# A change to a kernel

A Trainium2 kernel in raw Bass. Each change is traced through the code before it is run; then its result is given, and at the end why.

## The inputs

From the reference program:

~~~python
D_MODEL = 1024
BATCH = 1
SEQ = 512
DEPTH = 1
MEM_LEN = 256
CONV_W = 512
CONV_WIDTH = 3
ATT_HEADS = 8
ATT_DH = 64
ATT_W = ATT_HEADS * ATT_DH
MOBA_BLOCK = 256
MOBA_TOPK = 3
Q_CHUNK = 16
MEM_HEADS = 4
MEM_DH = 128
MEM_W = MEM_HEADS * MEM_DH
NUM_BUCKETS = 32
MAX_EXACT = NUM_BUCKETS // 2
MAX_DISTANCE = 1024
D_FF = 2816
FFN_CONV_WIDTH = 3
N_BRANCHES = 3
RMS_EPS = 1e-6
NEG = -1e30
IN_SPLITS = [CONV_W, CONV_W, CONV_W, ATT_W, ATT_W, ATT_W, MEM_W, D_MODEL, D_MODEL, D_MODEL]
IN_COLS = sum(IN_SPLITS)
IN_OFFSETS = list(np.cumsum(IN_SPLITS)[:-1])
HG_HEADS = 4
HG_DK = 128
HG_DV = 128
HG_WIDTH = HG_HEADS * HG_DV
SA_HEADS = 4
SA_DH = 64
SA_WIDTH = SA_HEADS * SA_DH
MEM_DH_2 = 64
MEM_WIDTH = MEM_HEADS * MEM_DH_2
MIX_WIDTH = HG_WIDTH + SA_WIDTH + MEM_WIDTH
IDX_HEADS = 8
IDX_DH = 64
TOPK_MAX = 256
N_MEM = 256
D_FF_2 = -(-8 * D_MODEL // (3 * 256)) * 256
CHUNK = 64
Q_BLOCK = 128
EPS = 1e-6
IN_WIDTH = sum(IN_SIZES)
f32 = jnp.float32
def setup_inputs(seed=0):
    out = dict(first_inputs(seed))
    for name, value in second_inputs(seed + 1).items():
        if name != "x":
            out[name + "_2"] = value
    return out
def setup_inputs(seed=0):
    import zlib
    import numpy as np
    out = dict(_drawn_inputs(seed))
    spreads = {}
    factors = {'g_mem': 7.573,
     'b_gate': 8.0,
     'ffn_conv_b': 5.857,
     'norm_mix_2': 6.531,
     'norm_mem_2': 41.967,
     'norm_ffn_2': 16.492,
     'hg_out_gain_2': 21.643,
     'sa_q_gain_2': 141.559,
     'sa_k_gain_2': 97.483,
     'mem_q_gain_2': 37.76,
     'mem_k_gain_2': 46.289}
    for name, (base, spread) in spreads.items():
        noise = np.random.default_rng([zlib.crc32(name.encode()), seed]).standard_normal(out[name].shape)
        drawn = base * np.exp(spread * noise) if base else spread * noise
        out[name] = __import__('jax').numpy.asarray(drawn.astype(out[name].dtype))
    for name, factor in factors.items():
        out[name] = (out[name] * factor).astype(out[name].dtype)
    return out
~~~

## The kernel

This version passes the check below. Parts that the changes do not touch are left out, as marked.

~~~python
import math
from contextlib import ExitStack
import numpy as np
import concourse.bass as bass
from concourse import mybir
F32 = mybir.dt.float32
F32R = mybir.dt.float32r
U8 = mybir.dt.uint8
ACT = mybir.ActivationFunctionType
ALU = mybir.AluOpType
AX = mybir.AxisListType
P = 128
D = 1024
KT = D // P
S = 512
TT = S // P
M = 256
MT = M // P
SLOT = 2048
COLS = SLOT // KT
DFF = 2816
FT = DFF // P
HEADS, DH = 8, 64
MHEADS, MDH = 4, 128
NB, NB_EXACT, NB_DIST = 32, 16, 1024
HG, HDK = 4, 128
SAH = 4
# ... lines 28 to 64 left out
PIECES = (0, 2, 4, KT)
# ... lines 66 to 72 left out
LOWS = [("mem", KT), ("x", KT), ("turn_mem", 4), ("turn_att", 4), ("conv", 4), ("merged", KT), ("mem_k2", KT),
        ("ffn", KT),
        ("mem_2", KT), ("x_2", KT), ("turn_mix", KT), ("ffn_2", KT)]
# ... lines 76 to 93 left out
class Slot:
    def __init__(self, bank, before, ready, load, per=0, ready_per=0):
        self.bank, self.before, self.ready, self.load = bank, before, ready, load
        self.per, self.ready_per = per, ready_per
def plan_banks():
    used, told = [0] * 8, [0] * 8
    slot = {}
    def use(key, bank, load=None):
        if load is None:
            told[bank] += 1
        slot[key] = Slot(bank, used[bank], told[bank] if load is None else load + 1, load)
        used[bank] += 1
    def tiles(name, n, banks=(0, 1, 2, 3), first=None, per=1):
        for t in range(n):
            last = first is not None and t % per == per - 1
            use((name, t), banks[t % len(banks)], first + t // per if last else None)
# ... lines 110 to 128 left out
    def attention(kind, n):
        for s in range(n):
            w = UNIT0[kind] + s
            use(("S", w), S_BANKS_2[s % 3] if kind == "mem_2" else S_BANKS[s % 4])
            use(("T", w), T_BANK)
            use(("O", w), O_BANK)
    tiles("mem_k", 4, first=0, per=2)
    tiles("mem_v", 4, (4, 5, 2, 3), first=2, per=2)
    use(("spread", "mem"), 6)
    tiles("qm", 4, first=FIRST["qm"], per=2)
    use(("spread", "x"), 6)
    tiles("bias", 2, (4, 5))
    attention("mem", MHEADS * TT)
    tiles("v", 8, (2, 3), first=FIRST["v"], per=4)
    tiles("turn_mem", 4)
    tiles("q", 4, first=FIRST["q"], per=2)
    tiles("k", 4, first=FIRST["k"], per=2)
    attention("att", HEADS * TT)
    tiles("cc", 4, (2, 3), first=FIRST["cc"], per=2)
    tiles("cv", 4, (2, 3), first=FIRST["cv"], per=2)
    tiles("cb", 4, (2, 3), first=FIRST["cb"], per=2)
# ... lines 150 to 152 left out
    tiles("w_out", KT, first=FIRST["w_out"], per=2)
# ... lines 154 to 157 left out
    tiles("up_second", 4, first=FIRST["up"] + 2, per=2)
# ... lines 159 to 161 left out
    tiles("mem_v2", 2, first=FIRST["mem_v2"], per=2)
# ... lines 163 to 170 left out
    tiles("hf", 4, first=FIRST["hf"], per=2)
    tiles("hq", 4, first=FIRST["hq"], per=2)
# ... lines 173 to 179 left out
    attention("mem_2", 2 * SAH * TT)
    tiles("hi", 8, (2, 3), first=FIRST["hi"], per=4)
    tiles("hg", 8, (2, 3), first=FIRST["hg"], per=4)
# ... lines 183 to 186 left out
    tiles("w_out_2", KT, (4, 5, 0, 1), first=FIRST["w_out_2"], per=2)
# ... lines 188 to 192 left out
class Chain:
    def __init__(self, engine, sem):
        self.engine, self.sem, self.n, self.add = engine, sem, 0, 0
# ... lines 196 to 199 left out
    def enter(self, i, per):
        self.start, self.per, self.add = self.n, per, i * per
    def leave(self, times):
        assert self.n - self.start == self.per, (self.n - self.start, self.per)
        self.n += self.per * (times - 1)
        self.add = 0
def build(nc, A, out):
    slot = plan_banks()
    ctx = ExitStack()
    with ctx:
        base = (nc.sbuf_base + 63) // 64 * 64
        K = 1024
        def at(name, offset, shape, dt=F32):
            return nc.alloc_sbuf_tensor_at(name, [P, *shape], dt, offset=base + offset)
# ... lines 214 to 216 left out
        raw = [at(f"raw{s}", (48 + 8 * s) * K, [SLOT]) for s in range(2)]
        w_hi = [at(f"w_hi{s}", (64 + 8 * s) * K, [SLOT], F32R) for s in range(2)]
        w_lo = [at(f"w_lo{s}", (80 + 8 * s) * K, [SLOT], F32R) for s in range(2)]
# ... lines 220 to 223 left out
        ssq_mem = at("ssq_mem", 102 * K, [M])
# ... lines 225 to 228 left out
        st = at("st", small + 3840, [6, 16])
        mx = at("mx", small + 4224, [8, 4])
        q_root = at("q_root", small + 1280, [2, 2, 16])
        AR = small + 4352
        rms = at("rms", AR + 96 * K, [S])
        for s, own_at in enumerate((40, 56, 44, 0)):
            w_hi.append(at(f"w_hi_own{s}", AR + own_at * K, [SLOT], F32R))
# ... lines 236 to 242 stand in the diff
        x_tok = at("x_tok", AR + 32 * K, [TT, D])
        qm = at("qm", AR + 48 * K, [4, S])
        mk = at("mk", AR + 56 * K, [4, M])
        mv = at("mv", AR + 60 * K, [MT, S])
        q = at("q", AR + 48 * K, [4, S])
        k = at("k", AR + 56 * K, [4, S])
        v = at("v", AR + 64 * K, [TT, S])
# ... lines 250 to 252 left out
        rms_mem = at("rms_mem", AR + 92 * K, [M])
# ... lines 254 to 269 left out
        mem2T = at("mem2T", 32 * K, [KT, M])
        mn2_hi = at("mn2_hi", 40 * K, [KT, M], F32R)
        mn2_lo = at("mn2_lo", AR + 88 * K, [KT, M], F32R)
        mix = at("mix", AR, [TT, D])
        g_tok = [at("g_tok0", AR + 64 * K, [TT, COLS]), at("g_tok1", AR + 26 * K, [TT, COLS])]
        abs_z = at("abs_z", AR + 16 * K, [HG * S])
        km_tok = at("km_tok", AR + 24 * K, [MT, M])
        km_sq = at("km_sq", AR + 40 * K, [MT, M])
        kmT = [at("kmT_even", AR + 26 * K, [2, M]), at("kmT_odd", AR + 24 * K, [2, M])]
        vm = at("vm", AR + 28 * K, [MT, M])
# ... lines 280 to 288 left out
        tok = [at(f"tok{c}", AR + (40 - 20 * c) * K, [TT, M]) for c in range(2)]
        tok_sq = at("tok_sq", AR + 44 * K, [TT, M])
# ... lines 291 to 295 left out
        sv = at("sv", AR + 68 * K, [TT, M])
# ... lines 297 to 303 left out
        th = [at(f"th{s}", AR + (24 + s) * K, [COLS]) for s in range(2)]
# ... lines 305 to 307 left out
        row_m = [at(f"row_m{s}", AR + (40 + s) * K, [M]) for s in range(NLP)]
        row_2 = [at(f"row_2{s}", AR + (72 + 2 * s) * K, [S]) for s in range(NLP)]
        pT_2 = [at(f"pT_2{s}", AR + (46 + 50 * s) * K, [TT, P]) for s in range(2)]
        assert base + AR + 98 * K <= nc.sbuf_usable_end, (base, AR, nc.sbuf_usable_end)
        bank = [ctx.enter_context(nc.psum_tensor(f"bank{b}", [P, 512], F32)) for b in range(8)]
        def sem(name):
            return ctx.enter_context(nc.semaphore(name))
        raw_full = [sem(f"raw_full{s}") for s in range(2)]
        hi_ready = sem("hi_ready")
        lo_ready = sem("lo_ready")
# ... lines 318 to 325 stand in the diff
        x_in = [sem("x_in0"), sem("x_in1")]
        vec_in, const_in, onehot_in = (sem(x_) for x_ in ("vec_in", "const_in", "onehot_in"))
        mem2_in, mask_in = sem("mem2_in"), sem("mask_in")
        set_up = sem("set_up")
        act_step, dve_step = sem("act_step"), sem("dve_step")
        squared = sem("squared")
        summed = sem("summed")
# ... lines 333 to 366 left out
        def turn(key, i=None):
            return slot[key].before if i is None else slot[key].before + slot[key].per * i
        def completion(key, i=None):
            s_ = slot[key]
            value = s_.ready if i is None else s_.ready + s_.ready_per * i
            return (bank_ready[s_.bank] if s_.load is None else w_used), value
# ... lines 373 to 375 left out
        def _(sp):
            def load(n):
                sp.dma_start(raw[n % 2][:, :], A["weights"][n, :, :]).then_inc(raw_full[n % 2], 16)
            def stream(first, last):
                if first % 2:
                    sp.wait_ge(lo_ready, first - 1)
                    load(first)
                    first += 1
                turns = (last - first) // 2
                with sp.Fori(0, turns) as i:
                    for c in range(2):
                        sp.wait_ge(lo_ready, first + c - 1 + 2 * i)
                        sp.dma_start(raw[c][:, :], A["weights"][bass.ds(first + c + 2 * i, 1), :, :]
                                     .rearrange("n p c -> p (n c)")).then_inc(raw_full[c], 16)
                if (last - first) % 2:
                    sp.wait_ge(lo_ready, last - 2)
                    load(last - 1)
            def toeplitz(pair):
                if pair >= 2:
                    sp.wait_ge(neg_max, UNIT0["att"] + 2 * TT * (pair - 1))
                src = A["bias_scratch"]
                for j in range(2):
# ... lines 398 to 424 stand in the diff
            x_half(1)
            sp.wait_ge(lo_ready, 3)
            load(4)
            sp.dma_start(x_tok[:, :, :], A["x_tok"].rearrange("(t p) d -> p t d", p=P)).then_inc(x_tok_in, 16)
            stream(5, FIRST["v"] + 2)
            sp.wait_ge(bank_free[slot["bias", 1].bank], turn(("bias", 1)) + 1)
            sp.dma_start(A["bias_scratch"], bias_row[0:HEADS, :]).then_inc(bias_saved, 16)
            sp.wait_ge(bias_saved, 16)
            toeplitz(0)
            toeplitz(1)
            stream(FIRST["v"] + 2, FIRST["cb"])
            toeplitz(2)
            stream(FIRST["cb"], FIRST["branch"])
# ... lines 438 to 447 stand in the diff
            sp.dma_start(causal[:, :], A["causal"]).then_inc(mask_in, 16)
            stream(FIRST["idx"] + 1, NLOADS)
            for j in range(KT):
                sp.wait_ge(bank_free[j % 4], turn(("down_2", j % 4), j // 4) + 1)
                sp.dma_start(out.rearrange("(k p) t -> k p t", p=P)[j, :, :], x[:, j, :]).then_inc(stored, 16)
            sp.wait_ge(stored, 16 * KT)
        @block.gpsimd
# ... lines 455 to 483 left out
        def _(act):
            link = Chain(act, act_step)
            n = {"sq": 0, "heads": 0, "x": 0}
            def ready(key, i=None):
                act.wait_ge(*completion(key, i))
            def frees(key, ins):
                ins.then_inc(bank_free[slot[key].bank], 1)
            def round_w(m, i=None, per=0):
# ... lines 492 to 502 stand in the diff
                if n["sq"] >= 2:
                    act.wait_ge(summed, n["sq"] - 1)
                nc.scalar.activation(square[n["sq"] % 2][:, 0:src.shape[-1]], src, ACT.Square).then_inc(squared, 1)
                n["sq"] += 1
            def root(width, sem_in, value):
                act.wait_ge(sem_in, value)
                nc.scalar.activation(st[:, 1, 0:width], st[:, 0, 0:width], ACT.Sqrt).then_inc(root_ready, 1)
            def norm_root(name, tokens):
                root(tokens // P, bank_free[7], turn(("sum", name)) + 1)
            def raised(hi, src, gain, j):
                nc.scalar.activation(hi, src, ACT.Copy, scale=vcol(gain, j)).then_inc(rounded, 1)
            def keep_rms(name, dst, tokens=S):
                ready(("spread", name))
                frees(("spread", name), nc.scalar.activation(dst[:, 0:tokens], B(("spread", name))[:, 0:tokens],
                                                             ACT.Copy))
            def tokens_out(name, dst, first=0, count=TT):
                for t in range(first, first + count):
                    ready((name, t))
                    frees((name, t), nc.scalar.activation(dst(t), B((name, t))[:, 0:COLS], ACT.Copy,
                                                          scale=st[:, 5, t % TT:t % TT + 1]))
            def turned(name, tiles, dst, scale=1.0):
                for j in tiles:
                    ready((name, j))
                    nc.scalar.activation(dst(j), B((name, j))[:, :], ACT.Copy, scale=scale).then_inc(rounded, 1)
            def attention(kind, count, between=None):
                rb, tb = (row, pT) if kind in ("mem", "att") else (row_2, pT_2)
                for s in range(count + LAG):
                    if s >= LAG:
                        w = UNIT0[kind] + s - LAG
                        keys = UNITS[w][3]
                        ready(("T", w))
                        if w >= 2:
                            ready(("O", w - 2))
                        frees(("T", w), nc.scalar.activation(
                            tb[w % 2][:, 0:keys // P, :], B(("T", w))[:, 0:keys].rearrange("p (c t) -> p c t", t=P),
                            ACT.Copy))
                    if s < count:
# ... lines 540 to 543 left out
                        if kind == "mem_2":
                            rb = row_m if unit == "mem_2" else row_2
                        src = rb[w % NLP][:, 0:keys]
                        if unit in ("mem", "mem_2"):
                            src = B(("S", w))[:, 0:keys]
                            if w >= NLP:
                                ready(("T", w - NLP))
                        scale = MDH ** -0.5 if kind == "mem" else 1.0
                        if kind == "mem_2":
                            scale = q_root[:, int(unit == "mem_2"), 0, SAH * i + h:SAH * i + h + 1]
# ... lines 554 to 557 left out
            def head_squares(src, dst):
                nc.scalar.activation(dst, src, ACT.Square).then_inc(heads_sq, 1)
            def head_root(width):
                n["heads"] += 1
                root(width, heads_ms, n["heads"])
            def wait_own(key):
                act.wait_ge(bank_free[slot[key].bank], turn(key) + 1)
            act.wait_ge(set_up, 1)
# ... lines 566 to 589 stand in the diff
                raised(h_hi[:, j, :], x[:, j, :], "g_pre_mix", j)
                if j == 3:
                    round_w(3)
                if j == 4:
                    keep_rms("mem", rms_mem, M)
            round_w(4)
            act.wait_ge(x_tok_in, 16)
            token_squares(x_tok, TT, 10)
            act.wait_ge(rms_col, 1)
            for m in range(2):
                for t in (2 * m, 2 * m + 1):
                    ready(("mem_v", t))
                    frees(("mem_v", t), nc.scalar.activation(mv[:, t % 2, m * COLS:(m + 1) * COLS],
                                                             B(("mem_v", t))[:, 0:COLS], ACT.Copy,
                                                             scale=st[:, 5, 8 + t % 2:9 + t % 2]))
            root(TT, mean_ready, 2)
            round_w(FIRST["qm"] + 1)
            keep_rms("x", rms)
            round_w(FIRST["qm"] + 2)
            for t in range(2):
                ready(("bias", t))
                frees(("bias", t), nc.scalar.activation(bias_row[0:HEADS, t * 512:(t + 1) * 512],
                                                        B(("bias", t))[0:HEADS, :], ACT.Copy))
            def value_tiles(s):
                if s % 2 == 0 and 2 <= s <= 16:
                    tokens_out("v", lambda t: v[:, t % 4, t // 4 * COLS:(t // 4 + 1) * COLS], first=s // 2 - 1, count=1)
                if s == 8:
                    round_w(FIRST["q"])
            round_w(FIRST["v"] + 1)
            attention("mem", MHEADS * TT, value_tiles)
            act.wait_ge(bias_saved, 16)
            turned("turn_mem", range(4), lambda j: br_hi[:, 8 + j, :])
            for m in range(5):
                round_w(FIRST["q"] + m + 1)
            def conv_loads(s):
                if s in CONV_STEPS:
                    round_w(FIRST["cc"] + 2 + CONV_STEPS.index(s))
            attention("att", HEADS * TT, conv_loads)
            turned("turn_att", range(4), lambda j: br_hi[:, 4 + j, :])
            for t in range(4):
                wait_own(("cb", t))
                nc.scalar.activation(br_hi[:, t, :], cy[:, t, :], ACT.Copy).then_inc(rounded, 1)
            def merged_hi(j):
                act.wait_ge(merge_add, 4 + 16 + j + 1)
                nc.scalar.activation(br_hi[:, j, :], merged[:, j, :], ACT.Copy).then_inc(rounded, 1)
            def gates(i, last=False):
                for half in range(2):
                    for m in range(3):
                        round_w(FIRST["branch"] + 3 * half + m + 1, i, 6)
                        for t in range(2 * m, 2 * m + 2) if m < 2 else ():
                            c = 8 * half + t
                            act.wait_ge(bank_free[slot["branch", c].bank], turn(("branch", c), i) + 1)
                            nc.scalar.activation(gate[:, t, :], gate[:, t, :], ACT.Sigmoid,
                                                 bias=vec[:, bass.ds(8 * i + (VEC["b_gate"] + 4 * half + t), 1)]
                                                 ).then_inc(gated, 1)
                        if last and half and m == 1:
# ... lines 646 to 652 left out
            for m in range(4):
                round_w((FIRST["w_out"] + m + 1) if m < 3 else FIRST["up"] + 1)
                if m == 2:
                    round_w(FIRST["mem_k2"])
                for j in (2 * m, 2 * m + 1):
                    if j == 5:
                        round_w(FIRST["up"])
                    ready(("w_out", j))
                    squares(B(("w_out", j))[:, :])
                    frees(("w_out", j), nc.scalar.activation(mixed[:, j, :], B(("w_out", j))[:, :], ACT.Copy))
                    if m == 1:
                        act.wait_ge(mem2_in, 16)
                        for c in range(4 * (j % 2), 4 * (j % 2) + 4):
                            raised(mn2_hi[:, c, :], mem2T[:, c, :], "norm_mem_2", c)
            def next_input(gain, j):
                n["x"] += 1
                act.wait_ge(x_ready, n["x"])
                raised(h_hi[:, j, :], x[:, j, :], gain, j)
                squares(x[:, j, :])
            norm_root("mix", S)
            for j in range(KT):
                next_input("g_pre_ffn", j)
                if j == 4:
                    round_w(FIRST["up"] + 2)
            norm_root("ffn", S)
            round_w(FIRST["up"] + 3)
            keep_rms("ffn", rms)
            def up_turn(name, it, i=None):
                for m in range(2):
                    if i is not None:
                        round_w(FIRST["up"] + m + 6, i, 2)
                    elif it:
                        round_w(FIRST["up"] + m + 4)
# ... lines 686 to 699 left out
                for c in range(2):
                    act.wait_ge(prod, 2 * it + (c + 1))
                    nc.scalar.activation(a_hi[:, bass.ds(1024 * it + 512 * c, 512)], y[2 + c][:, :], ACT.Copy
# ... lines 703 to 707 left out
            act.wait_ge(mem2_in, 32)
            for g in range(4):
                for m in range(3):
                    if 3 * g + m + 2 <= 12:
                        round_w(FIRST["down"] + 3 * g + m + 2)
                    if m:
                        j = 2 * g + m - 1
                        raised(mn2_hi[:, j, :], mem2T[:, j, :], "norm_mem_2", j)
                        squares(mem2T[:, j, :])
                for c in range(2) if g == 3 else ():
                    round_w(FIRST["iq"] + c)
                for j in (2 * g, 2 * g + 1):
                    ready(("down", j % 4), j // 4)
                    squares(B(("down", j % 4))[:, :])
                    frees(("down", j % 4), nc.scalar.activation(down[:, j * S:(j + 1) * S], B(("down", j % 4))[:, :],
                                                                ACT.Copy))
            norm_root("down", S + M)
            round_w(FIRST["idx"])
            act.wait_ge(rms_col, 3)
            def memory_out(key, t, bank_cols, dst, last):
                ready(key)
                ins = nc.scalar.activation(dst[:, t, :], B(key)[:, bank_cols], ACT.Copy,
# ... lines 730 to 732 left out
            for t in range(MT):
                memory_out(("mem_k2", 0), t, slice(t * M, (t + 1) * M), km_tok, t == MT - 1)
            for j in range(2):
                next_input("norm_mix_2", j)
            for t in range(MT):
                memory_out(("mem_v2", t), t, slice(0, M), vm, True)
# ... lines 739 to 746 left out
            frees(("iwT", 0), nc.scalar.activation(iwT[0:IDXH, :], B(("iwT", 0))[0:IDXH, :], ACT.Copy))
            ready(("iw", 0))
            act.wait_ge(rms_col, 4)
            for t in range(TT):
                ins = nc.scalar.activation(iw[:, t, :], B(("iw", 0))[:, t * IDXH:(t + 1) * IDXH], ACT.Copy,
                                           scale=st[:, 5, 4 + t:5 + t])
            frees(("iw", 0), ins)
            round_w(FIRST["hf"])
            for odd in range(2):
                rows_ = slice(64 * odd, 64 * odd + 64)
                for f in range(2):
                    ready(("turn_km", f))
                    ins = nc.scalar.activation(kmT[odd][rows_, f, :], B(("turn_km", f))[rows_, 0:M], ACT.Copy,
# ... lines 760 to 798 left out
            for lv in range(LEVELS):
                half = 1 << lv
# ... lines 801 to 884 left out
            def up_2_turn(name, i=None):
# ... lines 886 to 891 left out
                if i is not None:
                    round_w(FIRST["up_2"] + 5, i, 2)
                else:
                    round_w(FIRST["up_2"] + 3)
                for c in range(2):
                    act.wait_ge(prod, FT + 2 * it + (c + 1))
                    nc.scalar.activation(a_hi[:, bass.ds(1024 * it + 512 * c, 512)], y[2 + c][:, :], ACT.Copy
# ... lines 899 to 902 left out
            for m in range(2, 12):
                round_w(FIRST["down_2"] + m)
        @block.vector
        def _(dve):
# ... lines 907 to 914 left out
            def split_w(m, i=None, per=0):
                if i is None and m >= NLOADS:
                    return
                dve.wait_ge(hi_ready, m + 1 if i is None else m + 1 + per * i)
                nc.vector.tensor_tensor(w_lo[PLACE[m]][:, :], raw[m % 2][:, :], w_hi[PLACE[m]][:, :].bitcast(F32),
                                        ALU.subtract).then_inc(lo_ready, 1)
            def split_part(m, part):
                if part == 0:
                    dve.wait_ge(hi_ready, m + 1)
                cut = slice(part * SLOT // 2, (part + 1) * SLOT // 2)
                ins = nc.vector.tensor_tensor(w_lo[PLACE[m]][:, cut], raw[m % 2][:, cut],
                                              w_hi[PLACE[m]][:, cut].bitcast(F32), ALU.subtract)
                if part == 1:
                    ins.then_inc(lo_ready, 1)
# ... lines 929 to 967 left out
            def low_part(lo, src, hi, key=None):
                n["low"] += 1
                dve.wait_ge(rounded, n["low"])
                nc.vector.tensor_tensor(lo, src, hi.bitcast(F32), ALU.subtract).then_inc(split, 1)
# ... lines 972 to 974 left out
            def low_gained(lo, src, gain, hi, j):
                n["low"] += 1
                dve.wait_ge(rounded, n["low"])
                nc.vector.scalar_tensor_tensor(out=lo, in0=src, scalar=vcol(gain, j), in1=hi.bitcast(F32),
                                               op0=ALU.mult, op1=ALU.subtract).then_inc(split, 1)
            def residual(name, src, gain, next_gain, tiles, between=None):
                spread = B(("spread", name))[:, :]
                ready(("spread", name))
                for j in tiles:
# ... lines 984 to 991 left out
                    if j > 1:
                        low_gained(h_lo[:, j - 1, :], x[:, j - 1, :], next_gain, h_hi[:, j - 1, :], j - 1)
                        add_squares(False)
                    if j == 0:
                        low_gained(h_lo[:, j, :], x[:, j, :], next_gain, h_hi[:, j, :], j)
# ... lines 997 to 999 left out
                if j == KT - 1:
                    low_gained(h_lo[:, j, :], x[:, j, :], next_gain, h_hi[:, j, :], j)
                    add_squares(False)
            def times_rms(name, loads, dst, scale=None):
                for m in range(loads):
                    split_w(FIRST[name] + m + 1)
# ... lines 1006 to 1016 left out
            def attention(kind, count, bias_of, dst, between=None):
                rb = row if kind in ("mem", "att") else row_2
                for s in range(count + LAG + 1):
                    if s < count:
# ... lines 1021 to 1025 left out
                        if kind == "mem_2":
                            scale = q_root[:, int(UNITS[w][0] == "mem_2"), 1, SAH * i + h:SAH * i + h + 1]
                        if UNITS[w][0] in ("mem", "mem_2"):
                            link(nc.vector.reduce_max(mx[:, w % 8, 0:1], S_, AX.X))
                            if kind == "mem":
                                scale = -MDH ** -0.5
                        else:
                            if w >= NLP:
                                ready(("T", w - NLP))
# ... lines 1035 to 1040 left out
                    if s >= LAG + 1:
# ... lines 1042 to 1046 left out
                        d = dst(h, i) if kind != "mem_2" else dst(h, i, UNITS[w][0])
# ... lines 1048 to 1054 left out
            def token_norm(tokens, first, keep):
                count = tokens // P
                dve.wait_ge(tok_sums, 1 + keep_of.index(keep))
                nc.vector.tensor_scalar(st[:, 0, 0:count], st[:, 4, first:first + count], 1.0 / D, EPS, ALU.mult, ALU.add
                                        ).then_inc(mean_ready, 1)
                dve.wait_ge(mean_ready, 1 + keep_of.index(keep))
                inverse_root(count)
                nc.vector.tensor_copy(st[:, 5, keep:keep + count], st[:, 2, 0:count]).then_inc(rms_col, 1)
# ... lines 1063 to 1083 stand in the diff
                    split_w(3)
                if j in (4, 6):
                    for t in (2, 3) if j == 4 else (0, 1):
                        dve.wait_ge(bank_free[6], turn(("spread", "mem")) + 1)
                        ready(("mem_k", t))
                        frees(("mem_k", t), nc.vector.tensor_tensor(mk[:, t, :], B(("mem_k", t))[:, 0:M],
                                                                    rms_mem[:, :], ALU.mult))
            split_w(4)
            token_norm(S, 10, 0)
            split_w(5)
            wait_free(("spread", "x"))
            for t in range(4):
                ready(("qm", t))
                normal("qm", t, qm[:, t, :])
                if t == 1:
                    split_w(6)
            split_w(FIRST["v"] + 1)
            attention("mem", MHEADS * TT, None, lambda h, i: o_tok[:, i, h * MDH:(h + 1) * MDH],
# ... lines 1102 to 1104 left out
            for m in range(2):
                split_w(FIRST["k"] + m + 1)
# ... lines 1107 to 1111 left out
            split_w(FIRST["cc"] + 1)
# ... lines 1113 to 1116 left out
            def conv_branch(s):
                for part_ in range(2):
                    if s - part_ in CONV_STEPS:
                        split_part(FIRST["cc"] + 2 + CONV_STEPS.index(s - part_), part_)
                if s - 1 in CONV_TILE[4:8]:
                    t = CONV_TILE.index(s - 1) - 4
# ... lines 1123 to 1129 left out
                part_, t = divmod(CONV_TILE.index(s), 4)
# ... lines 1131 to 1150 left out
            def merges(i, last=False):
                for half in range(2):
                    for m in range(3):
                        split_w(FIRST["branch"] + 3 * half + m + 1, i, 6)
                        for t in range(2 * m, 2 * m + 2) if m < 2 else ():
                            dve.wait_ge(merge_add, 1 + 4 * half + t + 8 * i)
                            ready(("branch", 8 * half + t), i)
                            normal("branch", 8 * half + t, gate[:, t, :])
                    for t in range(4):
                        c = 8 * half + 4 + t
                        dve.wait_ge(gated, 4 * half + t + 1 + 8 * i)
# ... lines 1162 to 1165 left out
                        dve.wait_ge(merge_add, 4 + 4 * half + t + 8 * i)
                        nc.vector.tensor_tensor(merged[:, 4 * half + t, :], merged[:, 4 * half + t, :],
                                                part[t % 2][:, :], ALU.add).then_inc(merge_add, 1)
                        if last and half:
# ... lines 1170 to 1176 left out
            for m in range(4):
                split_w((FIRST["w_out"] + m + 1) if m < 3 else FIRST["up"] + 1)
                if m == 2:
                    split_w(FIRST["mem_k2"])
                for j in (2 * m, 2 * m + 1):
                    if j == 5:
                        split_w(FIRST["up"])
                    add_squares(j == 0)
                    if m == 1:
                        for c in range(4 * (j % 2), 4 * (j % 2) + 4):
                            low_gained(mn2_lo[:, c, :], mem2T[:, c, :], "norm_mem_2", mn2_hi[:, c, :], c)
# ... lines 1188 to 1193 left out
            split_w(FIRST["up"] + 2)
            norm_scale("ffn", S)
            split_w(FIRST["up"] + 3)
# ... lines 1197 to 1199 left out
            def up_turn(name, it, i=None):
                for m in range(2):
                    if i is not None:
                        split_w(FIRST["up"] + m + 6, i, 2)
                    elif it:
                        split_w(FIRST["up"] + m + 4)
# ... lines 1206 to 1223 left out
                for c in range(2):
                    dve.wait_ge(a_up, 2 * it + (c + 1))
                    nc.vector.tensor_tensor(a_lo[:, bass.ds(1024 * it + 512 * c, 512)], y[2 + c][:, :],
                                            a_hi[:, bass.ds(1024 * it + 512 * c, 512)].bitcast(F32), ALU.subtract
# ... lines 1228 to 1235 left out
            for g in range(4):
                for m in range(3):
                    if 3 * g + m + 2 <= 12:
                        split_w(FIRST["down"] + 3 * g + m + 2)
                    if m:
                        j = 2 * g + m - 1
                        low_gained(mn2_lo[:, j, :], mem2T[:, j, :], "norm_mem_2", mn2_hi[:, j, :], j)
                        add_squares(j == 0, M, ssq_mem)
                for c in range(2) if g == 3 else ():
                    split_w(FIRST["iq"] + c)
                for j in (2 * g, 2 * g + 1):
                    add_squares(j == 0)
            norm_scale("down", S, extra=M)
# ... lines 1249 to 1253 left out
            split_w(FIRST["idx"])
# ... lines 1255 to 1315 left out
            for m in range(2):
                if m == 0:
# ... lines 1318 to 1321 left out
                    nc.vector.scalar_tensor_tensor(out=lf[:, :], in0=lf[:, :], scalar=0.0, in1=abs_z[:, :],
                                                   op0=ALU.min, op1=ALU.subtract).then_inc(log_used, 1)
# ... lines 1324 to 1350 left out
            for lv in range(LEVELS):
                half = 1 << lv
# ... lines 1353 to 1358 left out
                nc.vector.tensor_tensor(pairs(sfx)[:, :, 0, :], pairs(sfx)[:, :, 0, :],
                                        pairs(lf)[:, :, 1, half - 1:half].to_broadcast([P, blocks, half]),
                                        ALU.subtract).then_inc(suffix_ready, 1)
# ... lines 1362 to 1378 left out
            def value_gate_tail(s):
# ... lines 1380 to 1384 left out
                if s in (4, 6):
# ... lines 1386 to 1389 left out
                    cut = slice((s - 4) * S, (s - 2) * S)
# ... lines 1391 to 1496 left out
        def _(pe):
# ... lines 1498 to 1503 left out
            def weights(m, i=None, per=0):
                pe.wait_ge(lo_ready, m + 1 if i is None else m + 1 + per * i)
# ... lines 1506 to 1587 left out
            def attention(kind, count, qk, vv, between=None):
                rb, tb = (row, pT) if kind in ("mem", "att") else (row_2, pT_2)
                for s in range(count + LAG + 1):
# ... lines 1591 to 1608 left out
                            ins = nc.tensor.transpose(B(("T", u_))[:, c * P:(c + 1) * P],
                                                      rb[u_ % NLP][:, c * P:(c + 1) * P], ident[:, :])
                        done(("T", u_), ins)
                    if s >= LAG + 1:
# ... lines 1613 to 1615 left out
                        pe.wait_ge(bank_free[slot["T", u_].bank], turn(("T", u_)) + 1)
# ... lines 1617 to 1634 left out
            for kt in range(KT):
                if kt == PIECES[2]:
                    weights(0)
                elif kt in PIECES:
                    pe.wait_ge(lo_piece, PIECES.index(kt) + 1)
# ... lines 1640 to 1792 left out
            pe.wait_ge(split, LOW_END["mem_2"])
# ... lines 1794 to 1838 left out
            def level_products(first, last):
                for p_ in range(first, last):
# ... lines 1841 to 1856 left out
                    if kt == 0:
                        if t % 4 == 0:
                            weights(ld)
                        claim(key)
                    ins = product(B(key)[:, 0:COLS], h_hi[:, kt, ts], h_lo[:, kt, ts], w(ld, 1)[:, kt, :],
# ... lines 1862 to 1873 left out
            for lv in range(LEVELS):
                half = 1 << lv
                pe.wait_ge(z_ready, lv + 1)
                pe.wait_ge(low_ready, lv + 1)
                for h in range(HG):
# ... lines 1879 to 1881 left out
                    for c in range(TT):
                        z_ = chunk(z[lv % 2], h, c)
                        upper = z_.rearrange("p (n two l) -> p n two l", two=2, l=half)[:, :, 1, :]
                        at_ = (h % 2 * TT + c) * P // 2
                        ins = nc.tensor.matmul(B(key)[:, at_:at_ + P // 2].rearrange("p (n l) -> p n l", l=half), z_,
# ... lines 1887 to 1925 left out
            def value_gate_tail(s):
                for p_ in range(4 * s, 4 * s + 4) if s < 2 * SAH * TT else ():
                    t, kt = divmod(p_, KT)
                    ld, key, ts = FIRST["hi"] + t // TT, (("hi", "hg")[t // 8], t % 8), slice(t % TT * P, (t % TT + 1) * P)
                    if kt == 0:
                        weights(ld)
                        claim(key)
                    ins = product(B(key)[:, 0:COLS], h_hi[:, kt, ts], h_lo[:, kt, ts], w(ld, 1)[:, kt, :],
# ... lines 1934 to 1942 left out
            attention("mem_2", 2 * SAH * TT,
                      lambda unit, h, i, keys: ((pair(mqT, h, i * P, (i + 1) * P), pair(kmT[h % 2], h, 0, M))
                                                if unit == "mem_2" else
                                                (pair(sqT, h, i * P, (i + 1) * P), pair(skT[h % 2], h, 0, keys))),
                      lambda unit, h, c: (vm if unit == "mem_2" else sv)[:, c, h * 64:(h + 1) * 64],
                      value_gate_tail)
            def out_product(c, kt):
                ld, key, cs = FIRST["w_out_2"], ("w_out_2", c), slice(c * P, (c + 1) * P)
                if kt == 0:
                    weights(ld)
# ... lines 1953 to 1969 left out
            for m in range(1, 4):
                weights(FIRST["w_out_2"] + m)
# ... lines 1972 to 1982 left out
def bucket_onehot():
    dist = np.arange(1024) - (S - 1)
    n = np.maximum(dist, NB_EXACT).astype(np.float32)
    large = NB_EXACT + (np.log(n / np.float32(NB_EXACT)) / np.float32(math.log(NB_DIST / NB_EXACT))
                        * np.float32(NB - NB_EXACT)).astype(np.int32)
    bucket = np.where(dist < NB_EXACT, dist, np.minimum(large, NB - 1))
    bucket = np.where(dist < 0, NB, bucket)
    return (bucket[None, :] == np.arange(NB + 1)[:, None]).astype(np.float32)
def level_masks():
    s, t = np.arange(P)[:, None], np.arange(P)[None, :]
    out = np.zeros((P, LEVELS + 1, P), np.uint8)
# ... lines 1994 to 1997 left out
def packed(w, cols=COLS, ktiles=KT):
    return w.reshape(ktiles, P, -1, cols).transpose(2, 1, 0, 3).reshape(-1, P, ktiles * cols)
def mixed_rows(w):
    hg, sa, mem = w[:HG * HDK], w[HG * HDK:HG * HDK + SAH * 64], w[HG * HDK + SAH * 64:]
    return np.concatenate([mem, hg, sa], 0)
def lay_out_weights(a):
    w_in, w_in2 = a["w_in"][0], a["w_in_2"][0]
    o = np.cumsum([0, 512, 512, 512, 512, 512, 512, 512, 1024, 1024, 1024])
    cb, cc, cv, q, k, v, qm, ga, gb, gc = (packed(w_in[:, o[j]:o[j + 1]]) for j in range(10))
    branches = []
    for g, w in ((ga, a["w_conv_out"]), (gb, a["w_attn_out"]), (gc, a["w_mem_out"])):
        w = packed(w[0], 512, 4)
        branches += [g[0:2], w[0:1], g[2:4], w[1:2]]
    def up(w):
        a_, g_ = packed(w[:, :DFF]), packed(w[:, DFF:])
        return np.stack([a_, g_], 1).reshape(2 * DFF // COLS, P, SLOT)
    def down(w):
        w = np.pad(w, ((0, 3 * 8 * P - DFF), (0, 0))).reshape(3, 8, P, 4, COLS)
        return w.transpose(3, 0, 2, 1, 4).reshape(12, P, SLOT)
    o = np.cumsum([0, 512, 512, 512, 512, 256, 256, 256, 512, 64, 8, 256])
    hq, hf, hi, hg, sq, sk, sv, iq, ik, iw, mq = (w_in2[:, o[j]:o[j + 1]] for j in range(11))
    idx = packed(np.pad(np.concatenate([ik, ik, iw], 1), ((0, 0), (0, COLS - 136))))
    kv2 = packed(a["w_mem_kv_2"][0])
    parts = [packed(a["w_mem_kv"][0]), qm, v, q, k, cc, cv, cb, *branches, packed(a["w_out"][0]), kv2[0:1],
             up(a["w_up"][0]), down(a["w_down"][0]), kv2[1:2], packed(iq), idx, packed(hf),
             packed(hq), packed(sq), packed(sk), packed(mq), packed(sv), packed(hi), packed(hg),
             packed(mixed_rows(a["w_out_2"][0])), up(a["w_ffn_in_2"][0]), down(a["w_ffn_out_2"][0])]
    return np.ascontiguousarray(np.concatenate(parts, 0))
def columns(a):
    col = lambda x: x.reshape(-1, P).T
    names = ["g_pre_mix", "g_post_mix", "g_pre_ffn", "g_post_ffn", "g_mem", "norm_mix_2", "norm_mem_2",
             "norm_ffn_2", "b_gate", "conv_mix_w", "ffn_conv_w", "ffn_conv_b"]
    heads = [np.tile(a[x + "_2"].reshape(-1), 2)[:, None] for x in ("sa_q_gain", "mem_q_gain", "sa_k_gain",
# ... lines 2031 to 2047 stand in the diff
        "onehot": bucket_onehot(),
        "masks": level_masks(),
        "causal": np.where(np.arange(P)[None, :] <= np.arange(P)[:, None], 0, NEG).astype(np.float32),
    }
    nc = bacc.Bacc("TRN2", target_bir_lowering=False, num_devices=1)
    A = {name: nc.dram_tensor(name, value.shape, mybir.dt.from_np(value.dtype), kind="ExternalInput").ap()
         for name, value in arrays.items()}
    A["bias_scratch"] = nc.dram_tensor("bias_scratch", (HEADS, 1024), F32, kind="Internal").ap()
    out = nc.dram_tensor("outT", (D, S), F32, kind="ExternalOutput").ap()
    build(nc, A, out)
    r = run_bass_kernel_spmd(nc, [arrays], core_ids=[0])
    return np.ascontiguousarray(r.results[0]["outT"].T)[None]
~~~

## The check

Each version is built for the chip and then run in the instruction-level simulator with its race detector on. The run must end, and the outputs must be finite and agree with the reference within bounds. A version can fail by a data race, a semaphore race, a deadlock, NaN or inf, wrong values, a read of memory that it has not written, or a refusal by the build. The simulator fills memory that was never written with NaN and refuses most reads of bytes that still belong to an earlier tile. The race detector takes semaphore waits and drains, with what follows from them, as order. Queue order serves between TensorE's matmuls and transposes, except in the row-tile case below; on another engine it does not order a compute instruction's write after an earlier compute instruction's read, whatever the distance. It also counts as data races, when nothing orders them, two engines on one PSUM bank and 32-partition quadrant, reads included; two matmuls from different row tiles of one tiling mode into one bank and quadrant; and two Pool instructions in which different Q7 cores both read or both write the same 16 partitions, the cores being counted from each operand's start partition. A wait on an engine's compute instruction covers its earlier compute instructions. Most reads of SBUF or PSUM bytes last written under another tensor's name are refused, padding included.

## Change 1, to the kernel above

~~~diff
--- before.py
+++ after.py
@@ -236,7 +236,7 @@
             w_lo.append(at(f"w_lo_own{s}", AR + (own_at + 8) * K, [SLOT], F32R))
         br_hi = at("br_hi", AR, [3 * 4, S], F32R)
         br_lo = at("br_lo", AR + 24 * K, [3 * 4, S], F32R)
-        memT = at("memT", AR + 48 * K, [KT, M])
+        lead = at("lead", AR + 48 * K, [KT, 2, M])
         mn_hi = at("mn_hi", AR + 72 * K, [KT, M], F32R)
         mn_lo = at("mn_lo", AR + 80 * K, [KT, M], F32R)
         mem_tok = at("mem_tok", AR, [MT, D])
@@ -318,8 +318,7 @@
         w_used = sem("w_used")
         bank_ready = [sem(f"bank_ready{b}") for b in range(8)]
         bank_free = [sem(f"bank_free{b}") for b in range(8)]
-        mem_in = [sem(f"mem_in{c}") for c in range(3)]
-        raw_piece_in = [sem("raw_piece_in0"), sem("raw_piece_in1"), raw_full[0]]
+        lead_in = [sem(f"lead_in{c}") for c in range(3)]
         hi_piece, lo_piece = sem("hi_piece"), sem("lo_piece")
         mem_tok_in, x_tok_in, tok_sums, mean_ready = (sem(x_) for x_ in ("mem_tok_in", "x_tok_in", "tok_sums",
                                                                          "mean_ready"))
@@ -398,27 +397,21 @@
                     sp.dma_start(toep[pair % 2][:, j, :],
                                  bass.AP(src.tensor, (2 * pair + j) * 1024, [[1, P], [1, 896]])
                                  ).then_inc(toep_in[pair % 2], 16)
-            def mem_piece(c):
+            def lead_piece(c):
                 piece = slice(PIECES[c], PIECES[c + 1])
-                sp.dma_start(memT[:, piece, :], A["memT"].rearrange("(k p) t -> p k t", p=P)[:, piece, :]
-                             ).then_inc(mem_in[c], 16)
-            def raw_piece(c):
-                piece = slice(PIECES[c] * COLS, PIECES[c + 1] * COLS)
-                sp.dma_start(raw[0][:, piece], A["weights"][0, :, piece]).then_inc(raw_piece_in[c], 16)
+                sp.dma_start(lead[:, piece, :, :], A["lead"][:, piece, :, :]).then_inc(lead_in[c], 16)
             def x_half(c):
                 half = slice(c * KT // 2, (c + 1) * KT // 2)
-                sp.dma_start(x[:, half, :], A["xT"].rearrange("(k p) t -> p k t", p=P)[:, half, :]).then_inc(x_in[c], 16)
+                sp.dma_start(x[:, half, :], A["xT"][:, half, :]).then_inc(x_in[c], 16)
             sp.dma_start(vec[:, :], A["vec"]).then_inc(vec_in, 16)
             for c in range(3):
-                mem_piece(c)
-                raw_piece(c)
+                lead_piece(c)
             load(1)
+            load(2)
             sp.dma_start(mem_tok[:, :, :], A["mem_tok"].rearrange("(t p) d -> p t d", p=P)).then_inc(mem_tok_in, 16)
             sp.dma_start(ident[:, :], A["ident"]).then_inc(const_in, 16)
             sp.dma_start(onehot[0:NB + 1, :], A["onehot"]).then_inc(onehot_in, 16)
             sp.dma_start(relb[0:NB, :], A["rel_bias"]).then_inc(onehot_in, 16)
-            sp.wait_ge(lo_ready, 1)
-            load(2)
             x_half(0)
             sp.wait_ge(lo_ready, 2)
             load(3)
@@ -438,10 +431,10 @@
             toeplitz(3)
             stream(FIRST["branch"], FIRST["w_out"] + 2)
             sp.wait_ge(w_used, FIRST["w_out"])
-            sp.dma_start(mem2T[:, :, :], A["mem2T"].rearrange("(k p) t -> p k t", p=P)).then_inc(mem2_in, 16)
+            sp.dma_start(mem2T[:, :, :], A["mem2T"][:, :, :]).then_inc(mem2_in, 16)
             stream(FIRST["w_out"] + 2, FIRST["down"] + 2)
             sp.wait_ge(w_used, FIRST["down"])
-            sp.dma_start(mem2T[:, :, :], A["mem2T"].rearrange("(k p) t -> p k t", p=P)).then_inc(mem2_in, 16)
+            sp.dma_start(mem2T[:, :, :], A["mem2T"][:, :, :]).then_inc(mem2_in, 16)
             stream(FIRST["down"] + 2, FIRST["idx"] + 1)
             sp.wait_ge(w_used, FIRST["mem_v2"])
             sp.dma_start(masks[:, :, :], A["masks"]).then_inc(mask_in, 16)
@@ -492,11 +485,11 @@
                 if i is None:
                     if m >= NLOADS:
                         return
-                    act.wait_ge(raw_full[m % 2], 16 * (m // 2 + 1))
+                    act.wait_ge(raw_full[m % 2], 16 * (m // 2 + m % 2))
                     if PREVIOUS[m] is not None:
                         act.wait_ge(w_used, PREVIOUS[m] + 1)
                 else:
-                    act.wait_ge(raw_full[m % 2], 16 * (m // 2 + 1) + 8 * per * i)
+                    act.wait_ge(raw_full[m % 2], 16 * (m // 2 + m % 2) + 8 * per * i)
                     act.wait_ge(w_used, m - 1 + per * i)
                 nc.scalar.activation(w_hi[PLACE[m]][:, :], raw[m % 2][:, :], ACT.Copy).then_inc(hi_ready, 1)
             def squares(src):
@@ -566,24 +559,22 @@
             nc.scalar.activation(st[:, 4, 15:16], ones[:, 0:1], ACT.Sqrt)
             act.wait_ge(vec_in, 16)
             for c in range(3):
-                act.wait_ge(mem_in[c], 16)
+                act.wait_ge(lead_in[c], 16)
+                piece = slice(PIECES[c], PIECES[c + 1])
+                nc.scalar.activation(w_hi[0][:, :].rearrange("p (k c) -> p k c", k=KT)[:, piece, :], lead[:, piece, 1, :],
+                                     ACT.Copy).then_inc(hi_ready if c == 2 else hi_piece, 1)
                 for j in range(PIECES[c], PIECES[c + 1]):
-                    raised(mn_hi[:, j, :], memT[:, j, :], "g_mem", j)
-                    if j == PIECES[c]:
-                        cut = slice(PIECES[c] * COLS, PIECES[c + 1] * COLS)
-                        act.wait_ge(raw_piece_in[c], 16)
-                        nc.scalar.activation(w_hi[0][:, cut], raw[0][:, cut], ACT.Copy
-                                             ).then_inc(hi_ready if c == 2 else hi_piece, 1)
+                    raised(mn_hi[:, j, :], lead[:, j, 0, :], "g_mem", j)
             def token_squares(src, count, first):
                 for t in range(count):
                     ins = nc.scalar.activation(src[:, t, :], src[:, t, :], ACT.Square,
                                                accum_out=st[:, 4, first + t:first + t + 1])
                 ins.then_inc(tok_sums, 1)
             round_w(1)
+            round_w(2)
             act.wait_ge(mem_tok_in, 16)
             token_squares(mem_tok, MT, 8)
             root(MT, mean_ready, 1)
-            round_w(2)
             for j in range(KT):
                 if j % 4 == 0:
                     act.wait_ge(x_in[j // 4], 16)
@@ -1063,21 +1054,21 @@
                 make_diag(count)
             keep_of = (8, 0)
             dve.wait_ge(vec_in, 16)
-            for j in range(KT):
-                low_gained(mn_lo[:, j, :], memT[:, j, :], "g_mem", mn_hi[:, j, :], j)
-                if j in PIECES:
-                    c = PIECES.index(j)
-                    cut = slice(PIECES[c] * COLS, PIECES[c + 1] * COLS)
-                    if c == 2:
-                        dve.wait_ge(hi_ready, 1)
-                    else:
-                        dve.wait_ge(hi_piece, c + 1)
-                    nc.vector.tensor_tensor(w_lo[0][:, cut], raw[0][:, cut], w_hi[0][:, cut].bitcast(F32), ALU.subtract
-                                            ).then_inc(lo_ready if c == 2 else lo_piece, 1)
+            for c in range(3):
+                piece = slice(PIECES[c], PIECES[c + 1])
+                if c == 2:
+                    dve.wait_ge(hi_ready, 1)
+                else:
+                    dve.wait_ge(hi_piece, c + 1)
+                tiled = lambda a: a[0][:, :].rearrange("p (k c) -> p k c", k=KT)[:, piece, :]
+                nc.vector.tensor_tensor(tiled(w_lo), lead[:, piece, 1, :], tiled(w_hi).bitcast(F32), ALU.subtract
+                                        ).then_inc(lo_ready if c == 2 else lo_piece, 1)
+                for j in range(PIECES[c], PIECES[c + 1]):
+                    low_gained(mn_lo[:, j, :], lead[:, j, 0, :], "g_mem", mn_hi[:, j, :], j)
             split_w(1)
+            split_w(2)
             dve.wait_ge(const_in, 16)
             token_norm(M, 8, 8)
-            split_w(2)
             for j in range(KT):
                 low_gained(h_lo[:, j, :], x[:, j, :], "g_pre_mix", h_hi[:, j, :], j)
                 if j == 3:
@@ -2031,17 +2022,20 @@
                                                                     "mem_k_gain")]
     heads.append(col(a["hg_out_gain_2"]))
     return np.ascontiguousarray(np.concatenate([col(a[x]) for x in names] + heads, 1))
+def partition_rows(a):
+    return np.ascontiguousarray(a.T.reshape(KT, P, -1).transpose(1, 0, 2))
 def kernel(**inputs):
     import concourse.bacc as bacc
     from concourse.bass_utils import run_bass_kernel_spmd
     a = {name: np.asarray(value) for name, value in inputs.items()}
+    weights = lay_out_weights(a)
     arrays = {
-        "weights": lay_out_weights(a),
-        "xT": np.ascontiguousarray(a["x"][0].T),
-        "memT": np.ascontiguousarray(a["mem"][0].T),
+        "weights": weights,
+        "xT": partition_rows(a["x"][0]),
+        "lead": np.stack([partition_rows(a["mem"][0]), weights[0].reshape(P, KT, COLS)], 2),
         "mem_tok": a["mem"][0],
         "x_tok": a["x"][0],
-        "mem2T": np.ascontiguousarray(a["mem_2"][0].T),
+        "mem2T": partition_rows(a["mem_2"][0]),
         "vec": columns(a),
         "rel_bias": a["rel_bias"],
         "ident": np.eye(P, dtype=np.float32),
~~~

### Trace

1. Hunks in the diff's order.
- `memT` (8 KiB at AR+48K) becomes `lead` [KT, 2, M], 16 KiB, at AR+48K to AR+64K.
- `mem_in` and `raw_piece_in` go; `lead_in[0..2]` come.
- SP: three `lead_piece` DMAs; `load(2)` moves up and loses `wait_ge(lo_ready, 1)`; `x_half` reads a [P, KT, S] source.
- `mem2T` is loaded from a source that already has partition rows, twice.
- ACT `round_w`: threshold becomes `16 * (m // 2 + m % 2)`.
- ACT start: the weight piece is rounded from `lead[..., 1, :]`, then `raised` from `lead[..., 0, :]`; `round_w(2)` moves before the token squares.
- DVE start: the weight split precedes the `low_gained` calls of each piece; `split_w(2)` moves before `token_norm`.
- Host: `partition_rows`, and `lead` by `np.stack`.

2. Host layout. `a["mem"][0]` is [256, 1024]. `a.T.reshape(8, 128, 256).transpose(1, 0, 2)` gives element [p, k, t] = mem[t, 128k+p], the same as the old `(k p) t -> p k t`. `x` gives [128, 8, 512] and `mem_2` gives [128, 8, 256]. `weights[0]` is [128, 2048]; `packed` orders the row as ktiles, then cols, so `reshape(P, KT, COLS)` puts k-tile k at index k. The stack on axis 2 needs equal shapes: COLS = 2048/8 = 256 = M. The result is [128, 8, 2, 256], with mem at 0 and weights at 1, as read. SBUF and DRAM slices agree: [128, n, 2, 256] with n = 2, 2, 4.

3. Semaphore thresholds. Load 0 no longer raises `raw_full[0]`. The increments on `raw_full[0]` are load 2 → 16, load 4 → 32, load 6 → 48; the formula gives 16*1, 16*2, 16*3. On `raw_full[1]`, load 1 → 16, load 3 → 32, load 5 → 48; the formula gives 16*(0+1), 16*(1+1), 16*(2+1). In loops, 8*per*i with per = 6 adds 48 per trip, three loads of each parity. An even m far on, such as 40, waits for 320, which is exactly loads 2 to 40. The Trainium skill's DMA page warns that two DMAs in flight on one semaphore can fill each other's count. Load 4 is issued only after `lo_ready` 3, so load 2 has landed by then; load 3 waits for `lo_ready` 2. Each `lead_in` has one DMA. The counts hold.

4. Can `load(2)` overwrite raw[0] too early? In the old code ACT and DVE read raw[0] for load 0. Both now read `lead[:, piece, 1, :]`, so raw[0] has no printed reader before load 2. Its first reader is `round_w(2)` after `raw_full[0] >= 16`; DVE follows through `hi_ready >= 3`. The order is complete.

5. The removed `lo_ready >= 1` wait also stood before `x_half(0)`. Did it guard x? The values published by `lo_ready` 1 are load 0's split and the mem work before it, using w_hi[0], w_lo[0], mn and lead. These lie at 64K and above, or in AR. The address of `x` is left out. Later printed code keeps x live beside h and beside mem2T at 32K, and no printed early access touches another tensor there. The onehot and relb DMAs already stand without a wait before it. Nothing printed about x depended on that wait.

6. ACT and DVE piece loop. For c=0: ACT waits `lead_in[0] >= 16`, writes w_hi[0] k 0..1, `hi_piece` = 1, then `raised` j = 0, 1 with `rounded` = 1, 2. DVE waits `hi_piece >= 1`, writes w_lo[0] k 0..1, `lo_piece` = 1, then waits `rounded` 1 and 2. For c=1: `hi_piece` 2, `rounded` 3, 4. For c=2: `hi_ready` 1, `rounded` 5..8, `lo_ready` 1, `split` up to 8. DVE never needs something that ACT issues later in a blocked position. Every DVE read of lead follows an ACT increment made after ACT's `lead_in` wait. Operands are [P, n, 256] on both sides, SBUF, 4 bytes, starting at partition 0; `bitcast(F32)` keeps the element size. They are legal for these engines.

7. PE side. It waits `lo_piece` 1 at kt 0, `lo_piece` 2 at kt 2, and `weights(0)` at kt 4; totals are unchanged. Did `lo_piece` formerly imply mn_lo[0], which it no longer does? Previously it covered only j = 0, 2, 4 at most beyond earlier ones, so j = 1, 3, 5, 6, 7 need a `split` wait anyway. That wait is in left-out lines; the order of `split` increments is unchanged at 1..8.

8. The new 8 KiB, AR+56K to AR+64K, overlaps `mk` (56..60K), `mv` (60..64K), `k` and `w_hi_own1`. Does a write land while lead is read?
- mk is first written by DVE at j == 4 for t = 2, 3. `ready(("mem_k", 2))` waits for a PE product that follows `weights(1)`, that is `lo_ready >= 2`, by the ordinary load order. DVE raises `lo_ready` 2 in `split_w(1)`, after all its lead reads. ACT's reads of lead are covered by `rounded >= 8`, which DVE awaited. So the write-after-read is ordered through PE, not by queue order alone.
- mv is written by ACT after `ready(("mem_v", t))`, PE products of load 2 or later, behind `lo_ready >= 3`; DVE's reads precede that.
- qm over 48..56K follows later still, by the same chain.
- Each of mk, mv, qm and k is written in full under its own name before being read. Load 0 goes to w_hi[0]; PLACE is left out, but own1 (56..64K) would collide with mk and mv in the passing code too if used while they live, and `k` comes afterwards.
- Neighbours: x_tok ends at 48K, v starts at 64K, and mn_hi starts at 72K. Lead touches none.

9. Does the earlier `round_w(2)` make a cycle? PREVIOUS is left out; for the two-buffer case it waits `w_used >= 1`, PE finishing load 0. That needs `split` 8 and `lo_ready` 1, both already issued by ACT and DVE. DVE's `split_w(2)` waits only `hi_ready` 3. Afterwards ACT does token squares, `tok_sums` 1; DVE computes `mean_ready` 1; ACT takes the root; DVE continues. The sequence agrees on both queues. SP's loads 1 and 2 need no wait, and load 3 needs `lo_ready` 2. Every wait is reached.

10. `mem2T` loads keep their `w_used` waits and their 16 and 32 thresholds; only the source layout changes, and the host matches it. No printed line uses `A["memT"]` or the old xT view.

11. Weighing: data, counts and order close. The riskiest new access is the DVE write of mk over lead's k-tiles 4 and 5. It is closed by `ready(("mem_k", t))` together with PE's `weights` wait on `lo_ready`. The remaining doubt lies in left-out placements. The forecast is that the version runs to the end with the right values.

Verdict before the run: it passes the check (chance of passing: 88 in 100).

### Result

The version passed the check. It also gave the right result on a Trainium2 chip.

## Why change 1 passed

A near version failed with a semaphore race:

~~~text
SemaphoreRace: Activation (I-449) waits for semaphore $100 raw_full0 >= 16, which can be met by SP (I-186) (incremented it to 16) and also by SP (I-188) (incremented it to 32): on hardware the wait may pass after either.
~~~

From that version to this one:

~~~diff
--- before.py
+++ after.py
@@ -319,5 +319,5 @@
         bank_ready = [sem(f"bank_ready{b}") for b in range(8)]
         bank_free = [sem(f"bank_free{b}") for b in range(8)]
-        lead_in = [sem("lead_in0"), sem("lead_in1"), raw_full[0]]
+        lead_in = [sem(f"lead_in{c}") for c in range(3)]
         hi_piece, lo_piece = sem("hi_piece"), sem("lo_piece")
         mem_tok_in, x_tok_in, tok_sums, mean_ready = (sem(x_) for x_ in ("mem_tok_in", "x_tok_in", "tok_sums",
@@ -486,9 +486,9 @@
                     if m >= NLOADS:
                         return
-                    act.wait_ge(raw_full[m % 2], 16 * (m // 2 + 1))
+                    act.wait_ge(raw_full[m % 2], 16 * (m // 2 + m % 2))
                     if PREVIOUS[m] is not None:
                         act.wait_ge(w_used, PREVIOUS[m] + 1)
                 else:
-                    act.wait_ge(raw_full[m % 2], 16 * (m // 2 + 1) + 8 * per * i)
+                    act.wait_ge(raw_full[m % 2], 16 * (m // 2 + m % 2) + 8 * per * i)
                     act.wait_ge(w_used, m - 1 + per * i)
                 nc.scalar.activation(w_hi[PLACE[m]][:, :], raw[m % 2][:, :], ACT.Copy).then_inc(hi_ready, 1)
~~~

The place where it could most easily have broken is the count on `raw_full[0]`. `load(2)` now goes out with no `wait_ge(lo_ready, 1)` before it, so it can be in flight together with the last lead piece. In the near version `lead_in[2]` was `raw_full[0]`: the last lead piece raised it to 16 and load 2 to 32, while ACT waited `act.wait_ge(lead_in[c], 16)`. Either DMA's increments could meet that wait, which is what the message says of `raw_full0 >= 16` with its two SP instructions (the first two DMAs on that semaphore: the last `lead_piece` and `load(2)`). The Trainium skill's DMA page states the same rule for the chip: two DMAs in flight on one semaphore can fill each other's count before the first has landed.

Here `lead_in = [sem(f"lead_in{c}") for c in range(3)]` gives the last piece its own semaphore. `raw_full[0]` then starts with load 2, and `16 * (m // 2 + m % 2)` moves the even thresholds down by one load: 16, 32, 48 for loads 2, 4, 6. Odd loads keep 16, 32, 48. Load 4 waits `lo_ready` 3, which follows load 2's landing, so no two loads on `raw_full[0]` overlap. The old kernel also shared `raw_full[0]`, in `raw_piece_in`; there the removed `lo_ready` wait held load 2 back.

The trace in hindsight. The forecast was right. Step 3 decided it: one DMA per `lead_in`, and the `raw_full` counts rechecked, which is where the near version raced. Step 8 is loose: "DVE awaited" `rounded` 8 holds, but its claim that `mk`, `mv`, `qm` and `k` are each "written in full" before a read rests partly on left-out lines, as do PLACE there, the address of `x` in step 5, the `split` waits in step 7 and PREVIOUS in step 9. Step 8 also misses an overlap: `w_lo_own2` lies at AR+52K to AR+60K, across `lead` and partly in its new 8 KiB, and when it is first written rests on the left-out PLACE. Step 5 is unsupported in "Later printed code keeps x live beside h and beside mem2T at 32K, and no printed early access touches another tensor there": the address of `x` is not printed, so whether an early access touches that place cannot be judged. The passes on simulator and chip revealed no fault from those doubts.

To carry over. When a change removes the wait that kept two DMAs on one semaphore apart, check that each increment a wait on that semaphore does not count is ordered after the wait or after the increments it counts (a semaphore of its own for each DMA now in flight is one way), and recount every threshold on the semaphore that lost a producer.
